# Two-layer mixer with windowed attention, gMLP, Fourier heads and a gated FFN

A Trainium2 kernel in raw Bass, and a series of changes to it. Each change is traced through the code, then its result is given.

The kernel keeps the residual stream `X` in SBUF and runs `DEPTH` layers in a loop on every engine, each layer being normalisation, input projection, gMLP, Fourier and windowed-attention heads, output projection and a gated FFN. The sync engine loads weights into six slots, where `WR[s]` shares its bytes with `WL[s]`; the Scalar engine makes the high part and the GPSIMD engine the low part, and the Tensor engine multiplies with `split3`. Matmul results land in eight PSUM banks `B[0]` to `B[7]`, which the Scalar and Vector engines read out or add into `X`. Many SBUF regions are reused over time, for example `VN` by weight slots 4 and 5 and `UV` by `BIAS`. All order between engines comes from hand-written semaphore counts, with initial credits such as `GU_CREDIT` and `DN_CREDIT` for the first trip of a loop.

## The inputs

The reference program's inputs, by name, type and shape:

~~~text
x: float32 [1, 1024, 1024]
norm_mix_g: float32 [2, 1024]
w_in: float32 [2, 1024, 2304]
rpb: float32 [2, 8, 15, 31]
gmlp_ln_g: float32 [2, 256]
gmlp_ln_b: float32 [2, 256]
w_spatial: float32 [2, 4, 128, 128]
b_spatial: float32 [2, 4, 128]
head_norm_g: float32 [2, 1024]
w_out: float32 [2, 1024, 1024]
norm_ffn_g: float32 [2, 1024]
w_gate: float32 [2, 1024, 2816]
w_up: float32 [2, 1024, 2816]
w_down: float32 [2, 2816, 1024]
final_norm_g: float32 [1024]
~~~

## The kernel

This version passes the check below. Parts that the changes do not touch are left out, as marked.

~~~python
from contextlib import ExitStack
import numpy as np
import concourse.bass as bass
from concourse import mybir
F32 = mybir.dt.float32
F32R = mybir.dt.float32r
F16 = mybir.dt.float16
ALU = mybir.AluOpType
ACT = mybir.ActivationFunctionType
AX_X = mybir.AxisListType.X
P = 128
D, S, DEPTH = 1024, 1024, 2
KT_D = D // P
HALF = 512
DH = 64
HA = D // (2 * DH)
HB = D // (4 * DH)
WA, WB = HA * DH, HB * DH
IN_W = 3 * WA + 2 * WB + WB
FF = -(-8 * D // (3 * 256)) * 256
FT = FF // P
NI = FT // 2
EPS = 1e-6
GW = 64
GROWS = S // GW
KH, KW = 8, 16
QR, QC = 8, 16
KR, KC = 12, 32
NKEY = KR * KC
NJ = GW // QC
BAND = [min(max(QC * j - KW // 2, 0), GW - KC) for j in range(NJ)]
BR, BC = 16, 48
BCOL = [BAND[j] - QC * j + QC for j in range(NJ)]
NEG = (-30528.0, 32768.0)
PROJ_SLOT = [p % 4 for p in range(18)]
OUT_SLOT = [4, 5, 0, 1, 2, 3, 4, 5]
PER_SLOT = [sum(s == t for t in PROJ_SLOT + OUT_SLOT) + NI for s in range(6)]
def nth_in_slot(seq, p, before=()):
    return sum(t == seq[p] for t in list(before) + list(seq[:p]))
GROUP_END = {3: 8, 7: 16, 11: 24, 15: 32, 17: 40, 21: 8, 25: 16}
ALL_SLOT = PROJ_SLOT + OUT_SLOT
USED = [sum(s == t and p not in GROUP_END for p, t in enumerate(ALL_SLOT)) for s in range(6)]
FFN_FIRST = [sum(s == t for t in PROJ_SLOT + OUT_SLOT) for s in range(6)]
OUT_ORDER = [4, 5, 6, 7, 0, 1, 2, 3]
SIL_CREDIT, GATED_CREDIT, SPLIT_CREDIT, ADD_CREDIT = 2, 2, 2, 20
GU_CREDIT, DN_CREDIT = 8, 16
FFT_STEPS = 13
ADDS = 16 * NI
KB = 1024
BASE = 16512
AT = dict(
    X=0, HH=32, HL=64,
    Q=96, K=112, AH=96, AL=104, SIL=112, TT=116,
    VN=128, UV=144, XC=160, BIAS=144, SQB=144,
    SQ=144, R=152, TN=156,
    Z=32, EO=40, MB=64, MC=72,
    AB=168, VB0=176, VB1=168, TW=184, MASK=184, L=190, PT=194.5, OT=197.5,
)
SLOT_AT = [168, 176, 184, 192, 128, 136]
def build(nc, x, win, wout, wg, wu, wd, bias, wsp, bsp, lng, lnb, gmix, ghead, gffn, gfin,
          tw, bd, onehot, mask, ident, out):
    ctx = ExitStack()
    with ctx:
        def at(name, kb, shape, dt=F32):
            return nc.alloc_sbuf_tensor_at(name, shape, dt, offset=BASE + int(kb * KB))
        X = at("x_res", AT["X"], [P, KT_D, S])
        HH = at("h_hi", AT["HH"], [P, KT_D, S], F32R)
        HL = at("h_lo", AT["HL"], [P, KT_D, S], F32R)
        QT = at("q_t", AT["Q"], [P, WA // P, S])
        KT = at("k_t", AT["K"], [P, WA // P, S])
        VN = at("v_tok", AT["VN"], [P, S // P, WA])
        UV = at("uv_tok", AT["UV"], [P, S // P, 2 * WB])
        XC = at("xc_tok", AT["XC"], [P, S // P, WB])
        BIAS = at("bias_rel", AT["BIAS"], [P, HA, BR, BC])
        SQB = at("mb_sq", AT["SQB"], [P, 32, DH])
        SQ = at("x_sq", AT["SQ"], [P, 4, HALF])
        R = at("rstd_bc", AT["R"], [P, 2, HALF])
        TN = at("x_normed", AT["TN"], [P, 2, HALF])
        Z = at("dft8", AT["Z"], [P, 8, WB])
        EO = at("dft8_even_odd", AT["EO"], [P, 8, WB])
        MB = at("mix_gate", AT["MB"], [P, 8, WB])
        MC = at("mix_fourier", AT["MC"], [P, 8, WB])
        AB = at("dft_t", AT["AB"], [P, 8, 256])
        VB = [at("v_band0", AT["VB0"], [P, 4, WA]), at("v_band1", AT["VB1"], [P, 4, WA])]
        TW = at("twiddle", AT["TW"], [P, 8, 2, 256])
        MASK = at("mask", AT["MASK"], [24, 2 * NJ, NKEY], F16)
        L = at("logits", AT["L"], [P, 3, NKEY])
        PT = at("probs_t", AT["PT"], [P, 2, NKEY])
        OT = at("att_tok", AT["OT"], [P, HA, DH])
        AH = at("act_hi", AT["AH"], [P, 2, S], F32R)
        AL = at("act_lo", AT["AL"], [P, 2, S], F32R)
        SIL = at("silu_g", AT["SIL"], [P, 2, HALF])
        TT = at("gated", AT["TT"], [P, 2, HALF])
        WH = [at(f"w_hi{s}", SLOT_AT[s], [P, 1024], F32R) for s in range(6)]
        WL = [at(f"w_lo{s}", SLOT_AT[s] + 4, [P, 1024], F32R) for s in range(6)]
        WR = [at(f"w_raw{s}", SLOT_AT[s] + 4, [P, 1024]) for s in range(6)]
        OUTS = at("out_t", AT["HH"], [P, KT_D, S])
        small = [200 * KB]
        def keep(name, shape, dt=F32):
            size = int(np.prod(shape[1:])) * (2 if dt == F16 else 4)
            t = nc.alloc_sbuf_tensor_at(name, shape, dt, offset=BASE + small[0])
            small[0] += -(-size // 32) * 32
            return t
        IDENT = keep("ident", [P, P])
        ONES = keep("ones", [P, P])
        BD = keep("channel_dft", [P, 2, P])
        ONEHOT = keep("onehot", [24, P], F16)
        WSP = keep("w_spatial_t", [P, HB, P])
        LNG = keep("ln_g", [P, WB])
        LNB = keep("ln_b", [P, WB])
        BSP = keep("b_spatial", [P, HB])
        GM = keep("g_mix", [P, KT_D])
        GH = keep("g_head", [P, KT_D])
        GF = keep("g_ffn", [P, KT_D])
        GO = keep("g_final", [P, KT_D])
        NHALF = keep("minus_half", [P, 32])
        ST = keep("bn_stats", [P, 8, 6])
        MV = keep("mean_var", [P, 8, 2])
        LR = keep("ln_rstd", [P, 8])
        SS = keep("head_ss", [P, 32])
        SR = keep("head_rstd", [P, 32])
        NM = keep("minus_max", [P, 4])
        SUM = keep("exp_sum", [P, 2, HA])
        RS = keep("exp_sum_inv", [P, HA])
        assert BASE + small[0] <= 229368
        B = [ctx.enter_context(nc.psum_tensor(f"bank{i}", [P, HALF], F32)) for i in range(8)]
        def sem(name):
            return ctx.enter_context(nc.semaphore(name))
        x_landed = [sem(f"x_landed{k}") for k in range(KT_D)]
        const_landed = sem("const_landed")
        layer_landed = sem("layer_landed")
        tw_landed, bias_landed, mask_landed = sem("tw_landed"), sem("bias_landed"), sem("mask_landed")
        vb_landed = [sem("vb_landed0"), sem("vb_landed1")]
        w_landed = [sem(f"w_landed{s}") for s in range(6)]
        w_hi = [sem(f"w_hi{s}") for s in range(6)]
        w_ready = [sem(f"w_ready{s}") for s in range(6)]
        w_used = [sem(f"w_used{s}") for s in range(6)]
        memsets = sem("memsets")
        dve_passed, sp_passed = sem("dve_passed"), sem("sp_passed")
        class Norm:
            def __init__(self, name):
                self.sq, self.ssq, self.v, self.r, self.t, self.hi, self.lo = (
                    sem(f"{name}_{x}") for x in ("sq", "ssq", "v", "r", "t", "hi", "lo"))
        n_mix, n_ffn, n_fin = Norm("nm"), Norm("nf"), Norm("no")
        acc_full, ev_act, ev_dve = sem("acc_full"), sem("ev_act"), sem("ev_dve")
        ln_stat, ln_var, ln_rstd, ln_step = sem("ln_stat"), sem("ln_var"), sem("ln_rstd"), sem("ln_step")
        sp_full, mb_made = sem("sp_full"), sem("mb_made")
        fft_step = sem("fft_step")
        dft_full, ab_made, cd_full, cd_done, mc_made = (
            sem("dft_full"), sem("ab_made"), sem("cd_full"), sem("cd_done"), sem("mc_made"))
        hs_sq, hs_red, hs_var, hs_rstd, hs_norm = (
            sem("hs_sq"), sem("hs_red"), sem("hs_var"), sem("hs_rstd"), sem("hs_norm"))
        bt_full, bt_hi, bt_lo = sem("bt_full"), sem("bt_hi"), sem("bt_lo")
        s_full, l_made, p_made, pt_full, pt_made, pv_done = (
            sem("s_full"), sem("l_made"), sem("p_made"), sem("pt_full"), sem("pt_made"), sem("pv_done"))
        o_inv, o_made, o_sq, o_red, o_var, o_rstd, o_norm = (
            sem("o_inv"), sem("o_made"), sem("o_sq"), sem("o_red"), sem("o_var"), sem("o_rstd"), sem("o_norm"))
        ot_full, ot_hi, ot_lo = sem("ot_full"), sem("ot_hi"), sem("ot_lo")
        out_full, out_added = sem("out_full"), sem("out_added")
        gu_full, sil_made, gated, a_hi, a_lo, dn_full, dn_added = (
            sem("gu_full"), sem("sil_made"), sem("gated"), sem("a_hi"), sem("a_lo"), sem("dn_full"),
            sem("dn_added"))
        out_ready, stored = sem("out_ready"), sem("stored")
        block = ctx.enter_context(nc.Block())
        def half(h):
            return slice(h * HALF, (h + 1) * HALF)
        def grid(ap):
            return ap.rearrange("p (r c) -> p r c", c=GW)
        MIX_TILES = [(k, h) for k in range(KT_D) for h in range(2)]
        FFN_TILES = [(k, h) for h in range(2) for k in range(KT_D)]
        def x_ready(e, l, k, h):
            e.wait_ge(x_landed[k], 16)
            e.wait_ge(dn_added, l * ADDS + (8 * h + k + 1 + ADD_CREDIT - 16))
        def x_mixed(e, l, k, h):
            e.wait_ge(out_added, l * 16 + (2 * k + h + 1))
        def qk_out(g, b):
            if g:
                return KT[:, b // 2, half(b % 2)]
            return QT[:, b // 2, :].rearrange("p (j h r c) -> p h r j c", j=NJ, h=2, c=QC)[:, b % 2]
        def qk_in(g, b):
            return B[b][:, :] if g else B[b][:, :].rearrange("p (r j c) -> p r j c", j=NJ, c=QC)
        def batch_out(t, b):
            k, q = 4 + b // 2, b % 2
            if b < 4:
                return t[:, k, half(q)]
            return t[:, k, :].rearrange("p (c a) -> p a c", a=8)[:, 4 * q:4 * q + 4, :]
        def batch_in(b):
            bank = B[6 + b % 2][:, :]
            return bank if b < 4 else bank.rearrange("p (a c) -> p a c", a=4)
        def tile_out(t, tile, k):
            j, rr = divmod(tile, 2)
            return grid(t[:, k, :])[:, QR * rr:QR * (rr + 1), QC * j:QC * (j + 1)]
        def tile_in(tile, k):
            return B[6 + tile % 2][:, k * P:(k + 1) * P].rearrange("p (r c) -> p r c", c=QC)
        @block.sync
        def _(sp):
            for k in range(KT_D):
                sp.dma_start(X[:, k, :], x[k]).then_inc(x_landed[k], 16)
            for dst, src in ((ONEHOT, onehot), (GO, gfin)):
                sp.dma_start(dst[:, :], src).then_inc(const_landed, 16)
            sp.dma_start(IDENT[:, :], ident).then_inc(const_landed, 16)
            sp.dma_start(BD[:, :, :], bd).then_inc(const_landed, 16)
            def passed():
                sp.sem_inc(sp_passed, 1)
            with sp.Fori(0, DEPTH) as l:
                sp.dma_start(GM[:, :], gmix[l]).then_inc(layer_landed, 16)
                sp.dma_start(GH[:, :], ghead[l]).then_inc(layer_landed, 16)
                sp.dma_start(GF[:, :], gffn[l]).then_inc(layer_landed, 16)
                sp.dma_start(LNG[:, :], lng[l]).then_inc(layer_landed, 16)
                sp.dma_start(LNB[:, :], lnb[l]).then_inc(layer_landed, 16)
                sp.dma_start(BSP[:, :], bsp[l]).then_inc(layer_landed, 16)
                sp.dma_start(WSP[:, :, :], wsp[l]).then_inc(layer_landed, 16)
                def wait_released(p):
                    passed()
                    s = ALL_SLOT[p]
                    if p not in GROUP_END:
                        nth = sum(ALL_SLOT[o] == s and o not in GROUP_END for o in range(p + 1))
                        sp.wait_ge(w_used[s], l * USED[s] + nth)
                    elif p < 18:
                        sp.wait_ge(acc_full, l * 40 + GROUP_END[p])
                    else:
                        sp.wait_ge(out_full, l * 16 + GROUP_END[p])
                def slot_free(p):
                    before = [o for o in range(p) if ALL_SLOT[o] == ALL_SLOT[p]]
                    if before:
                        wait_released(before[-1])
                    else:
                        sp.wait_ge(gu_full, l * (8 * NI) + GU_CREDIT)
                        passed()
                        sp.wait_ge(dn_full, l * (16 * NI) + DN_CREDIT)
                    passed()
                    return ALL_SLOT[p]
                for p in range(18):
                    s = slot_free(p)
                    if p < 16:
                        g, kk = p // 4, 2 * (p % 4)
                        src = win[l, kk:kk + 2, :, g * 512:(g + 1) * 512].rearrange("k p n -> p k n")
                        dst = WR[s][:, :].rearrange("p (k n) -> p k n", k=2)
                    else:
                        kk = 4 * (p - 16)
                        src = win[l, kk:kk + 4, :, 2048:2304].rearrange("k p n -> p k n")
                        dst = WR[s][:, :].rearrange("p (k n) -> p k n", k=4)
                    sp.dma_start(dst, src).then_inc(w_landed[s], 16)
                wait_released(14)
                wait_released(15)
                passed()
                sp.dma_start(TW[:, :, :, :], tw).then_inc(tw_landed, 16)
                passed()
                sp.wait_ge(ev_act, l * 28 + 12)
                passed()
                sp.wait_ge(ev_dve, l * 12 + 12)
                wait_released(17)
                def load_band(j):
                    for row in range(GROWS):
                        p0 = (row % 2) * GW + BAND[j]
                        q0 = (row % 4) * KC
                        sp.dma_start(VB[j % 2][q0:q0 + KC, row // 4, :],
                                     VN[p0:p0 + KC, row // 2, :]).then_inc(vb_landed[j % 2], 16)
                passed()
                load_band(0)
                sp.wait_ge(hs_red, l * 2 + 1)
                passed()
                sp.wait_ge(fft_step, l * FFT_STEPS + 2)
                passed()
                sp.dma_start(BIAS[:, :, :, :], bias[l]).then_inc(bias_landed, 16)
                sp.wait_ge(cd_full, l * 2 + 2)
                passed()
                sp.dma_start(MASK[:, :, :], mask).then_inc(mask_landed, 16)
                passed()
                load_band(1)
                sp.wait_ge(pv_done, l * 64 + 16)
                passed()
                load_band(2)
                sp.wait_ge(pv_done, l * 64 + 32)
                passed()
                load_band(3)
                for j in (0, 1):
                    sp.wait_ge(vb_landed[j], (l + 1) * 2 * GROWS * 16)
                    passed()
                for p in range(8):
                    s = slot_free(18 + p)
                    if p == 2:
                        sp.wait_ge(pv_done, l * 64 + 64)
                        passed()
                        sp.wait_ge(ot_full, l * 8 + 8)
                        passed()
                    g, kk = p // 4, OUT_ORDER[2 * (p % 4)]
                    sp.dma_start(WR[s][:, :].rearrange("p (k n) -> p k n", k=2),
                                 wout[l, kk:kk + 2, :, g * 512:(g + 1) * 512].rearrange("k p n -> p k n"))\
                      .then_inc(w_landed[s], 16)
                with sp.Fori(0, NI) as i:
                    for s in range(6):
                        wait_released((20, 21, 22, 23, 24, 25)[s])
                        passed()
                        if s < 4:
                            sp.wait_ge(gu_full, (l * NI + i) * 8 + (2 * s + 2 - 8 + GU_CREDIT))
                        else:
                            sp.wait_ge(dn_full, (l * NI + i) * 16 + DN_CREDIT)
                        passed()
                        src = (wg[l, 2 * i + s // 2] if s in (0, 2) else
                               wu[l, 2 * i + s // 2] if s in (1, 3) else wd[l, 2 * i + (s - 4)])
                        sp.dma_start(WR[s][:, :], src).then_inc(w_landed[s], 16)
            for h in range(2):
                for k in range(KT_D):
                    sp.wait_ge(out_ready, h * KT_D + k + 1)
# ... lines 306 to 313 left out
                def split_lo(s, nth):
                    pool.wait_ge(w_hi[s], nth)
                    nc.gpsimd.tensor_tensor(WL[s][:, :], WR[s][:, :], WH[s][:, :], ALU.subtract)\
                        .then_inc(w_ready[s], 1)
# ... lines 318 to 335 left out
        def _(act):
            act.sem_inc(sil_made, SIL_CREDIT)
            act.sem_inc(a_hi, SPLIT_CREDIT)
            def norm_squares(n, l, ready):
                for i in range(16):
                    h, k = divmod(i, KT_D)
                    ready(act, k, h)
                    if i >= 4:
                        act.wait_ge(n.ssq, l * 16 + i - 3)
                    nc.scalar.activation(SQ[:, i % 4, :], X[:, k, half(h)], ACT.Square).then_inc(n.sq, 1)
                for h in range(2):
                    act.wait_ge(n.v, l * 4 + 2 * h + 2)
                    nc.scalar.activation(R[:, h, :], R[:, h, :], ACT.Sqrt).then_inc(n.r, 1)
            def norm_hi(n, l, tiles):
                for i, (k, h) in enumerate(tiles):
                    act.wait_ge(n.t, l * 16 + i + 1)
                    nc.scalar.activation(HH[:, k, half(h)], TN[:, i % 2, :], ACT.Copy).then_inc(n.hi, 1)
            def split_hi(s, nth):
                act.wait_ge(w_landed[s], nth * 16)
                nc.scalar.activation(WH[s][:, :], WR[s][:, :], ACT.Copy).then_inc(w_hi[s], 1)
            with act.Fori(0, DEPTH) as l:
                def proj_hi(p):
                    if p < 18:
                        s = PROJ_SLOT[p]
                        split_hi(s, l * PER_SLOT[s] + nth_in_slot(PROJ_SLOT, p) + 1)
# ... lines 361 to 395 left out
                    nc.scalar.activation(AB[:, 2 * b:2 * b + 2, :], B[b][:, :], ACT.Copy).then_inc(ab_made, 1)
                act.wait_ge(cd_full, l * 2 + 2)
                for b in range(4):
                    nc.scalar.activation(MC[:, 2 * b:2 * b + 2, :], B[4 + b][:, :], ACT.Copy).then_inc(mc_made, 1)
                act.wait_ge(mc_made, l * 4 + 4)
                nc.scalar.activation(EO[:, :, :], MC[:, :, :], ACT.Square).then_inc(hs_sq, 1)
                for t in range(72):
                    if t < 64:
                        act.wait_ge(l_made, l * 64 + t + 1)
                        if t >= 16 and t % 8 == 0:
                            act.wait_ge(o_inv, l * 8 + t // 8 - 1)
                        nc.scalar.activation(L[:, t % 3, :], L[:, t % 3, :], ACT.Exp, scale=-1.0,
                                             bias=NM[:, t % 4:t % 4 + 1],
                                             accum_out=SUM[:, (t // 8) % 2, t % 8:t % 8 + 1]).then_inc(p_made, 1)
                    if t < 8:
                        k = 4 + t // 2
                        act.wait_ge(bt_full, l * 8 + t + 1)
                        nc.scalar.activation(batch_out(HH, t), batch_in(t), ACT.Copy,
                                             scale=GH[:, k:k + 1]).then_inc(bt_hi, 1)
                    tile, ph = divmod(t - 8, 8)
                    if t >= 10 and ph == 2:
                        act.wait_ge(o_made, l * 8 + tile + 1)
                        if tile < 2:
                            act.wait_ge(bt_lo, l * 8 + 7 + tile)
                        else:
                            act.wait_ge(ot_lo, l * 32 + 4 * (tile - 1))
                        nc.scalar.activation(B[6 + tile % 2][:, :].rearrange("p (h d) -> p h d", d=DH), OT[:, :, :],
                                             ACT.Square).then_inc(o_sq, 1)
                    if t >= 14 and ph == 6:
                        act.wait_ge(ot_full, l * 8 + tile + 1)
                        for k in range(4):
                            nc.scalar.activation(tile_out(HH, tile, k), tile_in(tile, k), ACT.Copy,
                                                 scale=GH[:, k:k + 1]).then_inc(ot_hi, 1)
                for p in range(8):
                    s = OUT_SLOT[p]
                    split_hi(s, l * PER_SLOT[s] + nth_in_slot(OUT_SLOT, p, PROJ_SLOT) + 1)
                norm_squares(n_ffn, l, lambda e, k, h: x_mixed(e, l, k, h))
                norm_hi(n_ffn, l, FFN_TILES)
                with act.Fori(0, NI) as i:
                    F = (l * NI + i) * 4
                    for s in range(4):
                        split_hi(s, l * PER_SLOT[s] + i + (FFN_FIRST[s] + 1))
                    def silu(f, h):
                        act.wait_ge(gu_full, (l * NI + i) * 8 + (4 * f + h + 1 + GU_CREDIT))
                        act.wait_ge(gated, F + (2 * f + h - 1 + GATED_CREDIT))
                        nc.scalar.activation(SIL[:, h, :], B[h][:, :], ACT.Silu).then_inc(sil_made, 1)
                    def gated_hi(f, h):
                        act.wait_ge(gated, F + (2 * f + h + 1 + GATED_CREDIT))
                        nc.scalar.activation(AH[:, f, half(h)], TT[:, h, :], ACT.Copy).then_inc(a_hi, 1)
# ... lines 445 to 457 left out
        def _(dve):
# ... lines 459 to 461 left out
            def norm_var(n, l):
                for h in range(2):
                    dve.wait_ge(n.ssq, l * 16 + 8 * h + 8)
                    nc.vector.tensor_scalar(R[:, h, :], B[h][:, :], 1.0 / D, EPS, ALU.mult, ALU.add).then_inc(n.v, 1)
                    dve.wait_ge(n.v, l * 4 + 2 * h + 1)
                    nc.vector.reciprocal(R[:, h, :], R[:, h, :]).then_inc(n.v, 1)
            def norm_split(n, l, g, tiles):
                def lo(i):
                    k, h = tiles[i]
                    dve.wait_ge(n.hi, l * 16 + i + 1)
                    nc.vector.tensor_tensor(HL[:, k, half(h)], TN[:, i % 2, :], HH[:, k, half(h)],
                                            ALU.subtract).then_inc(n.lo, 1)
                for i, (k, h) in enumerate(tiles):
                    if i < 2:
                        dve.wait_ge(n.r, l * 2 + (tiles[i][1] if tiles[1][1] else 0) + 1)
                    if h == 1 and not tiles[1][1]:
                        dve.wait_ge(n.r, l * 2 + 2)
# ... lines 479 to 485 left out
            with dve.Fori(0, DEPTH) as l:
                dve.wait_ge(layer_landed, (l + 1) * (7 * 16))
                norm_var(n_mix, l)
                norm_split(n_mix, l, GM, MIX_TILES)
                for g in range(3):
                    for b in range(1, 8, 2):
                        dve.wait_ge(acc_full, l * 40 + g * 8 + b + 1)
                        if g < 2:
                            nc.vector.tensor_scalar(qk_out(g, b), qk_in(g, b),
                                                    (DH ** -0.5, 1.0)[g], None, ALU.mult).then_inc(ev_dve, 1)
                        else:
                            nc.vector.tensor_copy(VN[:, b, :], B[b][:, :]).then_inc(ev_dve, 1)
                for b in range(8):
                    dve.wait_ge(ev_act, l * 28 + 12 + b + 1)
                    nc.vector.bn_stats(ST[:, b, :], UV[:, b, WB:2 * WB]).then_inc(ln_stat, 1)
                    dve.wait_ge(ln_stat, l * 16 + 2 * b + 1)
                    dve.sem_inc(dve_passed, 1)
                    nc.vector.bn_aggr(MV[:, b, :], ST[:, b, :]).then_inc(ln_stat, 1)
                dve.wait_ge(ln_stat, l * 16 + 16)
                nc.vector.tensor_scalar(LR[:, :], MV[:, :, 1], EPS, None, ALU.add).then_inc(ln_var, 1)
                dve.wait_ge(ln_rstd, l + 1)
                for b in range(8):
                    nc.vector.tensor_scalar(UV[:, b, WB:2 * WB], UV[:, b, WB:2 * WB], MV[:, b, 0:1], LR[:, b:b + 1],
# ... lines 509 to 518 left out
                def fft(ins, wait=False):
                    ins.then_inc(fft_step, 1)
                    step[0] += 1
                    if wait:
                        dve.wait_ge(fft_step, l * FFT_STEPS + step[0])
# ... lines 524 to 526 left out
                T = AB
# ... lines 528 to 546 left out
                def head_norm(n, m, sq):
                    dve.wait_ge(hs_sq, l * 2 + n + 1)
                    if n:
                        dve.wait_ge(hs_rstd, l * 2 + n)
                    nc.vector.tensor_reduce(SS[:, :], sq, AX_X, ALU.add).then_inc(hs_red, 1)
                    dve.wait_ge(hs_red, l * 2 + n + 1)
                    nc.vector.tensor_scalar(SS[:, :], SS[:, :], 1.0 / DH, EPS, ALU.mult, ALU.add).then_inc(hs_var, 1)
                def head_scale(n, m):
                    dve.wait_ge(hs_rstd, l * 2 + n + 1)
                    v = m[:, :, :].rearrange("p n (h d) -> p (n h) d", d=DH)
                    nc.vector.tensor_tensor(v, v, SR[:, :].rearrange("p (g a) -> p g a", a=1)
                                            .to_broadcast([P, 32, DH]), ALU.mult).then_inc(hs_norm, 1)
# ... lines 559 to 562 left out
                for t in range(72):
                    if t == 0:
                        dve.wait_ge(bias_landed, (l + 1) * 16)
                    if t < 64:
                        j, rr, h = t // 16, (t // 8) % 2, t % 8
                        dve.wait_ge(s_full, l * 64 + t + 1)
                        if t >= 3:
                            dve.wait_ge(pt_full, l * 64 + t - 2)
                        dve.sem_inc(dve_passed, 1)
                        r0, c0 = 4 * (1 - rr), BCOL[j]
                        nc.vector.tensor_tensor_reduce(
                            L[:, t % 3, :].rearrange("p (r c) -> p r c", c=KC),
                            B[t % 2][:, 0:NKEY].rearrange("p (r c) -> p r c", c=KC),
                            BIAS[:, h, r0:r0 + KR, c0:c0 + KC], -1.0, 3e38, ALU.add, ALU.min,
                            NM[:, t % 4:t % 4 + 1]).then_inc(l_made, 1)
                    if 1 <= t <= 64:
                        u = t - 1
                        dve.wait_ge(pt_full, l * 64 + u + 1)
                        if u >= 2:
                            dve.wait_ge(pv_done, l * 64 + u - 1)
                        nc.vector.tensor_copy(PT[:, u % 2, :], B[2 + u % 2][:, 0:NKEY]).then_inc(pt_made, 1)
                    if t == 2:
                        head_scale(1, MC)
                    if 1 <= t <= 8:
# ... lines 587 to 589 left out
                        nc.vector.scalar_tensor_tensor(out=batch_out(HL, b), in0=batch_in(b), scalar=GH[:, k:k + 1],
                                                       in1=batch_out(HH, b), op0=ALU.mult,
                                                       op1=ALU.subtract).then_inc(bt_lo, 1)
                    tile, ph = divmod(t - 8, 8)
                    if t >= 10 and ph == 2:
                        dve.wait_ge(p_made, l * 64 + 8 * tile + 8)
                        nc.vector.reciprocal(RS[:, :], SUM[:, tile % 2, :]).then_inc(o_inv, 1)
# ... lines 597 to 625 left out
                for g in range(2):
                    for b in range(8):
                        k, h = 4 * g + b // 2, b % 2
                        dve.wait_ge(out_full, l * 16 + g * 8 + b + 1)
                        nc.vector.tensor_tensor(X[:, k, half(h)], B[b][:, :], X[:, k, half(h)],
                                                ALU.add).then_inc(out_added, 1)
                norm_var(n_ffn, l)
                norm_split(n_ffn, l, GF, FFN_TILES)
                with dve.Fori(0, NI) as i:
                    F = (l * NI + i) * 4
# ... lines 636 to 646 left out
                    for n in range(16):
                        h, k = divmod(n, 8)
                        dve.wait_ge(dn_full, (l * NI + i) * 16 + (n + 1 + DN_CREDIT))
                        nc.vector.tensor_tensor(X[:, k, half(h)], B[4 + n % 4][:, :], X[:, k, half(h)], ALU.add)\
# ... lines 651 to 659 left out
        def _(pe):
            pe.sem_inc(gu_full, GU_CREDIT)
            pe.sem_inc(dn_full, DN_CREDIT)
            pe.wait_ge(memsets, 2)
            pe.wait_ge(const_landed, 4 * 16)
            def norm_sum(n, l):
                for i in range(16):
                    h, k = divmod(i, KT_D)
                    if n is n_ffn and k == 0:
                        pe.wait_ge(out_added, l * 16 + 8 + h + 1)
                    pe.wait_ge(n.sq, l * 16 + i + 1)
                    nc.tensor.matmul(B[h][:, :], ONES[:, :], SQ[:, i % 4, :], start=(k == 0), stop=(k == KT_D - 1))\
                        .then_inc(n.ssq, 1)
            def split3(bank, lh, ll, rh, rl, start, stop):
                nc.tensor.matmul(bank, lh, rh, start=start, stop=False)
                nc.tensor.matmul(bank, lh, rl, start=False, stop=False)
                return nc.tensor.matmul(bank, ll, rh, start=False, stop=stop)
            with pe.Fori(0, DEPTH) as l:
                norm_sum(n_mix, l)
                def wait_piece(seq, p, before=()):
                    s = seq[p]
                    pe.wait_ge(w_ready[s], l * PER_SLOT[s] + nth_in_slot(seq, p, before) + 1)
                    return s
                def bank_free(g, b):
                    if 1 <= g <= 3:
                        if b % 2 == 0:
                            pe.wait_ge(ev_act, l * 28 + (g - 1) * 4 + b // 2 + 1)
                        else:
                            pe.wait_ge(ev_dve, l * 12 + (g - 1) * 4 + b // 2 + 1)
                    elif g == 4:
                        pe.wait_ge(ev_act, l * 28 + 12 + b + 1)
                for g in range(5):
                    per = 2 if g < 4 else 4
                    n = 512 if g < 4 else WB
                    for k in range(KT_D):
                        p = 4 * g + k // per
                        s = wait_piece(PROJ_SLOT, p) if k % per == 0 else PROJ_SLOT[p]
                        wh = WH[s][:, (k % per) * n:(k % per + 1) * n]
                        wl = WL[s][:, (k % per) * n:(k % per + 1) * n]
# ... lines 699 to 713 left out
                        if k % per == per - 1 and p not in GROUP_END:
                            mm.then_inc(w_used[s], 1)
                pe.wait_ge(layer_landed, (l + 1) * (7 * 16))
                pe.wait_ge(ln_step, l * 10 + 10)
                for h in range(HB):
# ... lines 719 to 722 left out
                def position_dft(f, banks):
                    m = slice(f * P, (f + 1) * P)
                    for a in range(8):
                        bank = B[banks + a // 2][:, (a % 2) * 256:(a % 2 + 1) * 256]
                        zr, zi = min(a, 8 - a), 4 + min(a, 8 - a)
                        both = a not in (0, 4)
                        mm = nc.tensor.matmul(bank, Z[:, zr, m], TW[:, a, 0, :], start=True, stop=not both)
                        if both:
                            mm = nc.tensor.matmul(bank, Z[:, zi, m], TW[:, a, 1, :], start=False, stop=True)
                        if a % 2:
                            mm.then_inc(dft_full, 1)
                def channel_dft(f):
                    for a in range(8):
                        pe.wait_ge(ab_made, l * 8 + 4 * f + a // 2 + 1)
                        bank = B[4 + a // 2][:, (a % 2) * 256 + f * P:(a % 2) * 256 + (f + 1) * P]
                        nc.tensor.matmul(bank, AB[:, a, 0:P], BD[:, 0, :], start=True, stop=False)
                        mm = nc.tensor.matmul(bank, AB[:, a, P:2 * P], BD[:, 1, :], start=False, stop=True)
                    mm.then_inc(cd_full, 1)
# ... lines 741 to 762 left out
                def turn_probs(t):
                    pe.wait_ge(p_made, l * 64 + t + 1)
                    if t >= 2:
                        pe.wait_ge(pt_made, l * 64 + t - 1)
                    for n in range(3):
                        mm = nc.tensor.transpose(B[2 + t % 2][:, n * P:(n + 1) * P], L[:, t % 3, n * P:(n + 1) * P],
                                                 IDENT[:, :])
                    mm.then_inc(pt_full, 1)
# ... lines 771 to 785 left out
                def turn_batch(b):
                    pe.wait_ge(hs_norm, l * 2 + b // 4 + 1)
                    if b < 2:
                        pe.wait_ge(mc_made, l * 4 + 4)
                    else:
                        pe.wait_ge(bt_lo, l * 8 + b - 1)
                    src = (MB, MC)[b // 4]
                    f, q = divmod(b % 4, 2)
                    for n in range(4):
                        mm = nc.tensor.transpose(B[6 + b % 2][:, n * P:(n + 1) * P],
                                                 src[:, 4 * q + n, f * P:(f + 1) * P], IDENT[:, :])
                    mm.then_inc(bt_full, 1)
# ... lines 798 to 816 left out
                for g in range(2):
                    for n, k in enumerate(OUT_ORDER):
                        p = 4 * g + n // 2
                        s = wait_piece(OUT_SLOT, p, PROJ_SLOT) if n % 2 == 0 else OUT_SLOT[p]
                        if g == 0 and n == 0:
                            pe.wait_ge(ot_lo, l * 32 + 32)
                        for b in range(8):
                            if n == 0 and g == 1:
                                pe.wait_ge(out_added, l * 16 + b + 1)
                            m, h = slice((n % 2) * 512 + b // 2 * P, (n % 2) * 512 + (b // 2 + 1) * P), half(b % 2)
                            mm = split3(B[b][:, :], WH[s][:, m], WL[s][:, m], HH[:, k, h], HL[:, k, h],
# ... lines 828 to 833 left out
                with pe.Fori(0, NI) as i:
                    F = (l * NI + i) * 4
                    for f in range(2):
                        for g in range(2):
                            s = 2 * f + g
                            pe.wait_ge(w_ready[s], l * PER_SLOT[s] + i + (FFN_FIRST[s] + 1))
                            for h in range(2):
                                pe.wait_ge(gated if g else sil_made, F + (2 * f + h - 1 + GATED_CREDIT))
                                for k in range(KT_D):
                                    if f == 0 and g == 0:
                                        pe.wait_ge(n_ffn.lo, l * 16 + (h * KT_D + k + 1))
                                    m = slice(k * P, (k + 1) * P)
                                    mm = split3(B[2 * g + h][:, :], WH[s][:, m], WL[s][:, m],
# ... lines 847 to 861 left out
def constants():
    b = np.arange(P)[:, None, None]
    a = np.arange(8)[None, :, None]
    c = np.arange(P)[None, None, :]
    th = 2 * np.pi * (b * (a + 8 * c) % S) / S
    sign = np.where(np.arange(8) > 4, -1.0, 1.0)[None, :, None]
    tw = np.stack([np.concatenate([np.cos(th), -np.sin(th)], 2),
                   np.concatenate([np.sin(th), np.cos(th)], 2) * sign], 2)
    f = np.arange(P)
    same = f[:, None] // DH == f[None, :] // DH
    ph = 2 * np.pi * ((f[:, None] % DH) * (f[None, :] % DH) % DH) / DH
    scale = (S * DH) ** -0.5
    bd = np.stack([np.cos(ph) * same * scale, np.sin(ph) * same * scale], 1)
    onehot = np.zeros((24, P), np.float32)
    qr, qc = np.divmod(np.arange(P), QC)
    onehot[qr, np.arange(P)] = NEG[1]
    onehot[8 + qc, np.arange(P)] = NEG[1]
    mask = np.zeros((24, 2, NJ, KR, KC), np.float32)
    for rr in range(2):
        key = 4 * rr + np.arange(KR)
        for q in range(QR):
            first = min(max(QR * rr + q - KH // 2, 0), GROWS - KH)
            mask[q, rr, :, (key < first) | (key >= first + KH), :] = NEG[0]
    for j in range(NJ):
        key = BAND[j] + np.arange(KC)
        for q in range(QC):
            first = min(max(QC * j + q - KW // 2, 0), GW - KW)
            mask[8 + q, :, j, :, (key < first) | (key >= first + KW)] = NEG[0]
    return dict(tw=tw.astype(np.float32), bd=bd.astype(np.float32), ident=np.eye(P, dtype=np.float32),
                onehot=onehot.astype(np.float16),
                mask=mask.reshape(24, 2 * NJ, NKEY).astype(np.float16))
def features(g):
    return np.ascontiguousarray(np.swapaxes(g.reshape(g.shape[:-1] + (KT_D, P)), -1, -2))
def lay_out(x, norm_mix_g, w_in, rpb, gmlp_ln_g, gmlp_ln_b, w_spatial, b_spatial, head_norm_g, w_out,
            norm_ffn_g, w_gate, w_up, w_down, final_norm_g):
    ff = (DEPTH, KT_D, P, FT, P)
    pad = np.pad(rpb, ((0, 0), (0, 0), (4, 4), (16, 16)))
    qr, qc = np.divmod(np.arange(P), QC)
    rows = np.arange(BR)[None, :] - qr[:, None] + 7
    cols = np.arange(BC)[None, :] - qc[:, None] + 15
    bias = pad[:, :, rows[:, :, None], cols[:, None, :]]
    return dict(
        x=np.ascontiguousarray(x[0].T).reshape(KT_D, P, S),
        win=w_in.reshape(DEPTH, KT_D, P, IN_W), wout=w_out.reshape(DEPTH, KT_D, P, D),
        wg=np.ascontiguousarray(w_gate.reshape(ff).transpose(0, 3, 2, 1, 4)).reshape(DEPTH, FT, P, D),
        wu=np.ascontiguousarray(w_up.reshape(ff).transpose(0, 3, 2, 1, 4)).reshape(DEPTH, FT, P, D),
        wd=w_down.reshape(DEPTH, FT, P, D),
        bias=np.ascontiguousarray(bias.transpose(0, 2, 1, 3, 4)),
        wsp=np.ascontiguousarray(w_spatial.transpose(0, 3, 1, 2)),
        bsp=np.ascontiguousarray(b_spatial.transpose(0, 2, 1)),
        lng=np.ascontiguousarray(np.broadcast_to(gmlp_ln_g[:, None], (DEPTH, P, WB))),
        lnb=np.ascontiguousarray(np.broadcast_to(gmlp_ln_b[:, None], (DEPTH, P, WB))),
        gmix=features(norm_mix_g), ghead=features(head_norm_g), gffn=features(norm_ffn_g),
        gfin=features(final_norm_g), **constants())
def kernel(**inputs):
    import concourse.bacc as bacc
    from concourse.bass_utils import run_bass_kernel_spmd
    nc = bacc.Bacc("TRN2", target_bir_lowering=False, num_devices=1)
    arrays = lay_out(**{k: np.asarray(v) for k, v in inputs.items()})
    args = {n: nc.dram_tensor(f"in_{n}", a.shape, mybir.dt.from_np(a.dtype), kind="ExternalInput").ap()
            for n, a in arrays.items()}
    args["out"] = nc.dram_tensor("out_t_dram", (KT_D, P, S), F32, kind="ExternalOutput").ap()
    build(nc, **args)
    got = run_bass_kernel_spmd(nc, [{f"in_{n}": a for n, a in arrays.items()}], core_ids=[0])
    return np.ascontiguousarray(got.results[0]["out_t_dram"].reshape(D, S).T)[None]
~~~

## The check

Each version is built for the chip and then run in the instruction-level simulator with its race detector on. The run must end, and the outputs must be finite and agree with the reference within bounds. A version can fail by a data race (a PSUM bank conflict among them), a semaphore race, a deadlock, NaN or inf, wrong values, a read of memory that it has not written, or a refusal by the build. The simulator fills memory that was never written with NaN and refuses most reads of bytes that still belong to an earlier tile.

## Change 1, to the kernel above

~~~diff
--- before.py
+++ after.py
@@ -4,7 +4,7 @@
 from concourse import mybir
 F32 = mybir.dt.float32
 F32R = mybir.dt.float32r
-F16 = mybir.dt.float16
+BF16 = mybir.dt.bfloat16
 ALU = mybir.AluOpType
 ACT = mybir.ActivationFunctionType
 AX_X = mybir.AxisListType.X
@@ -31,7 +31,7 @@
 BAND = [min(max(QC * j - KW // 2, 0), GW - KC) for j in range(NJ)]
 BR, BC = 16, 48
 BCOL = [BAND[j] - QC * j + QC for j in range(NJ)]
-NEG = (-30528.0, 32768.0)
+NEG = -1e9
 PROJ_SLOT = [p % 4 for p in range(18)]
 OUT_SLOT = [4, 5, 0, 1, 2, 3, 4, 5]
 PER_SLOT = [sum(s == t for t in PROJ_SLOT + OUT_SLOT) + NI for s in range(6)]
@@ -83,7 +83,7 @@
         AB = at("dft_t", AT["AB"], [P, 8, 256])
         VB = [at("v_band0", AT["VB0"], [P, 4, WA]), at("v_band1", AT["VB1"], [P, 4, WA])]
         TW = at("twiddle", AT["TW"], [P, 8, 2, 256])
-        MASK = at("mask", AT["MASK"], [24, 2 * NJ, NKEY], F16)
+        MASK = at("mask", AT["MASK"], [24, 2 * NJ, NKEY], BF16)
         L = at("logits", AT["L"], [P, 3, NKEY])
         PT = at("probs_t", AT["PT"], [P, 2, NKEY])
         OT = at("att_tok", AT["OT"], [P, HA, DH])
@@ -97,14 +97,14 @@
         OUTS = at("out_t", AT["HH"], [P, KT_D, S])
         small = [200 * KB]
         def keep(name, shape, dt=F32):
-            size = int(np.prod(shape[1:])) * (2 if dt == F16 else 4)
+            size = int(np.prod(shape[1:])) * (2 if dt == BF16 else 4)
             t = nc.alloc_sbuf_tensor_at(name, shape, dt, offset=BASE + small[0])
             small[0] += -(-size // 32) * 32
             return t
         IDENT = keep("ident", [P, P])
         ONES = keep("ones", [P, P])
         BD = keep("channel_dft", [P, 2, P])
-        ONEHOT = keep("onehot", [24, P], F16)
+        ONEHOT = keep("onehot", [24, P], BF16)
         WSP = keep("w_spatial_t", [P, HB, P])
         LNG = keep("ln_g", [P, WB])
         LNB = keep("ln_b", [P, WB])
@@ -665,8 +665,6 @@
             def norm_sum(n, l):
                 for i in range(16):
                     h, k = divmod(i, KT_D)
-                    if n is n_ffn and k == 0:
-                        pe.wait_ge(out_added, l * 16 + 8 + h + 1)
                     pe.wait_ge(n.sq, l * 16 + i + 1)
                     nc.tensor.matmul(B[h][:, :], ONES[:, :], SQ[:, i % 4, :], start=(k == 0), stop=(k == KT_D - 1))\
                         .then_inc(n.ssq, 1)
@@ -874,22 +872,23 @@
     bd = np.stack([np.cos(ph) * same * scale, np.sin(ph) * same * scale], 1)
     onehot = np.zeros((24, P), np.float32)
     qr, qc = np.divmod(np.arange(P), QC)
-    onehot[qr, np.arange(P)] = NEG[1]
-    onehot[8 + qc, np.arange(P)] = NEG[1]
+    onehot[qr, np.arange(P)] = 1
+    onehot[8 + qc, np.arange(P)] = 1
     mask = np.zeros((24, 2, NJ, KR, KC), np.float32)
     for rr in range(2):
         key = 4 * rr + np.arange(KR)
         for q in range(QR):
             first = min(max(QR * rr + q - KH // 2, 0), GROWS - KH)
-            mask[q, rr, :, (key < first) | (key >= first + KH), :] = NEG[0]
+            mask[q, rr, :, (key < first) | (key >= first + KH), :] = NEG
     for j in range(NJ):
         key = BAND[j] + np.arange(KC)
         for q in range(QC):
             first = min(max(QC * j + q - KW // 2, 0), GW - KW)
-            mask[8 + q, :, j, :, (key < first) | (key >= first + KW)] = NEG[0]
+            mask[8 + q, :, j, :, (key < first) | (key >= first + KW)] = NEG
+    import ml_dtypes
     return dict(tw=tw.astype(np.float32), bd=bd.astype(np.float32), ident=np.eye(P, dtype=np.float32),
-                onehot=onehot.astype(np.float16),
-                mask=mask.reshape(24, 2 * NJ, NKEY).astype(np.float16))
+                onehot=onehot.astype(ml_dtypes.bfloat16),
+                mask=mask.reshape(24, 2 * NJ, NKEY).astype(ml_dtypes.bfloat16))
 def features(g):
     return np.ascontiguousarray(np.swapaxes(g.reshape(g.shape[:-1] + (KT_D, P)), -1, -2))
 def lay_out(x, norm_mix_g, w_in, rpb, gmlp_ln_g, gmlp_ln_b, w_spatial, b_spatial, head_norm_g, w_out,
~~~

The change stores `MASK` and `ONEHOT` in bfloat16 with `NEG` as -1e9 against ones, and removes the `out_added` wait from `norm_sum` for `n_ffn`. Two things are to be checked: whether the bfloat16 mask product still drives every excluded key's weight to zero, and whether `B[0]` and `B[1]` have been added into `X` before `norm_sum` overwrites them.

Each column of `ONEHOT` now holds 1 at rows `qr` and `8 + qc`, and `MASK` holds -1e9 in one or both of those rows at excluded keys, so the product at an excluded key is about -1e9 or -2e9. Bfloat16 has fp32's exponent range, so -1e9 survives to within one percent, and the exponential that far below the row maximum is 0. The mask holds.

The Vector engine's second add on `B[0]`, with `g == 1` and `b == 0`, makes the ninth `out_added` of the layer. In its projection loop the Tensor engine waits for `l * 16 + b + 1`, which ends at 8. `norm_sum` then waits only for `n.sq`, and through `x_mixed` squares 0 to 3 ask for `out_added` 1, 3, 5 and 7. None reaches 9.

`B[1]` is covered, because square 7 asks for 15 and stands ahead of square 8. For `B[0]`, the matmul with `start=(k == 0)` may write while the add still reads. The Trainium skill (PSUM — Partial Sum Buffer) calls this a bank collision that the hardware does not arbitrate.

Verdict: it fails with a data race.

Result: the version failed with a data race.

~~~text
PsumBankConflict: PSUM bank conflict (core 0): PE WRITE(bank0) and the earlier DVE READ(bank0) both use PSUM bank 0, partitions 0-31, and nothing orders them: the earlier instruction is DVE instruction #379 and engine PE is only synchronized with DVE instructions through #378. Two engines may not access one 2048-byte PSUM bank within the same 32-partition quadrant at the same time, reads included and whether or not their bytes overlap (here partitions 0-127 on DVE and 0-127 on PE): the bank is one single-ported RAM per partition and the hardware does not arbitrate. On trn2 the NEFF runs to completion and NRT reports TRAINIUM_NC_ERROR_TYPE_PSUM_COLLISION (NRT_EXEC_COMPLETED_WITH_ERR, code 1004), a colliding read can return corrupted data and a colliding Activation or DVE write is mostly dropped; measured for every pairing of a PE write, an Activation read or write and a DVE read or write in one block, clean across quadrants and across banks. Order the two with a semaphore wait, or put them on different banks. (neuron-cc's scheduler fences such pairs, in a pass concourse does not run; Tile serializes the accesses to each PSUM bank.)
[cut]
~~~

## Change 2, to the kernel above

~~~diff
--- before.py
+++ after.py
@@ -4,7 +4,7 @@
 from concourse import mybir
 F32 = mybir.dt.float32
 F32R = mybir.dt.float32r
-F16 = mybir.dt.float16
+BF16 = mybir.dt.bfloat16
 ALU = mybir.AluOpType
 ACT = mybir.ActivationFunctionType
 AX_X = mybir.AxisListType.X
@@ -31,7 +31,7 @@
 BAND = [min(max(QC * j - KW // 2, 0), GW - KC) for j in range(NJ)]
 BR, BC = 16, 48
 BCOL = [BAND[j] - QC * j + QC for j in range(NJ)]
-NEG = (-30528.0, 32768.0)
+NEG = -1e9
 PROJ_SLOT = [p % 4 for p in range(18)]
 OUT_SLOT = [4, 5, 0, 1, 2, 3, 4, 5]
 PER_SLOT = [sum(s == t for t in PROJ_SLOT + OUT_SLOT) + NI for s in range(6)]
@@ -83,7 +83,7 @@
         AB = at("dft_t", AT["AB"], [P, 8, 256])
         VB = [at("v_band0", AT["VB0"], [P, 4, WA]), at("v_band1", AT["VB1"], [P, 4, WA])]
         TW = at("twiddle", AT["TW"], [P, 8, 2, 256])
-        MASK = at("mask", AT["MASK"], [24, 2 * NJ, NKEY], F16)
+        MASK = at("mask", AT["MASK"], [24, 2 * NJ, NKEY], BF16)
         L = at("logits", AT["L"], [P, 3, NKEY])
         PT = at("probs_t", AT["PT"], [P, 2, NKEY])
         OT = at("att_tok", AT["OT"], [P, HA, DH])
@@ -97,14 +97,14 @@
         OUTS = at("out_t", AT["HH"], [P, KT_D, S])
         small = [200 * KB]
         def keep(name, shape, dt=F32):
-            size = int(np.prod(shape[1:])) * (2 if dt == F16 else 4)
+            size = int(np.prod(shape[1:])) * (2 if dt == BF16 else 4)
             t = nc.alloc_sbuf_tensor_at(name, shape, dt, offset=BASE + small[0])
             small[0] += -(-size // 32) * 32
             return t
         IDENT = keep("ident", [P, P])
         ONES = keep("ones", [P, P])
         BD = keep("channel_dft", [P, 2, P])
-        ONEHOT = keep("onehot", [24, P], F16)
+        ONEHOT = keep("onehot", [24, P], BF16)
         WSP = keep("w_spatial_t", [P, HB, P])
         LNG = keep("ln_g", [P, WB])
         LNB = keep("ln_b", [P, WB])
@@ -296,7 +296,6 @@
                             sp.wait_ge(gu_full, (l * NI + i) * 8 + (2 * s + 2 - 8 + GU_CREDIT))
                         else:
                             sp.wait_ge(dn_full, (l * NI + i) * 16 + DN_CREDIT)
-                        passed()
                         src = (wg[l, 2 * i + s // 2] if s in (0, 2) else
                                wu[l, 2 * i + s // 2] if s in (1, 3) else wd[l, 2 * i + (s - 4)])
                         sp.dma_start(WR[s][:, :], src).then_inc(w_landed[s], 16)
@@ -498,8 +497,8 @@
                 for b in range(8):
                     dve.wait_ge(ev_act, l * 28 + 12 + b + 1)
                     nc.vector.bn_stats(ST[:, b, :], UV[:, b, WB:2 * WB]).then_inc(ln_stat, 1)
+                    dve.wait_ge(layer_landed, 16)
                     dve.wait_ge(ln_stat, l * 16 + 2 * b + 1)
-                    dve.sem_inc(dve_passed, 1)
                     nc.vector.bn_aggr(MV[:, b, :], ST[:, b, :]).then_inc(ln_stat, 1)
                 dve.wait_ge(ln_stat, l * 16 + 16)
                 nc.vector.tensor_scalar(LR[:, :], MV[:, :, 1], EPS, None, ALU.add).then_inc(ln_var, 1)
@@ -874,22 +873,23 @@
     bd = np.stack([np.cos(ph) * same * scale, np.sin(ph) * same * scale], 1)
     onehot = np.zeros((24, P), np.float32)
     qr, qc = np.divmod(np.arange(P), QC)
-    onehot[qr, np.arange(P)] = NEG[1]
-    onehot[8 + qc, np.arange(P)] = NEG[1]
+    onehot[qr, np.arange(P)] = 1
+    onehot[8 + qc, np.arange(P)] = 1
     mask = np.zeros((24, 2, NJ, KR, KC), np.float32)
     for rr in range(2):
         key = 4 * rr + np.arange(KR)
         for q in range(QR):
             first = min(max(QR * rr + q - KH // 2, 0), GROWS - KH)
-            mask[q, rr, :, (key < first) | (key >= first + KH), :] = NEG[0]
+            mask[q, rr, :, (key < first) | (key >= first + KH), :] = NEG
     for j in range(NJ):
         key = BAND[j] + np.arange(KC)
         for q in range(QC):
             first = min(max(QC * j + q - KW // 2, 0), GW - KW)
-            mask[8 + q, :, j, :, (key < first) | (key >= first + KW)] = NEG[0]
+            mask[8 + q, :, j, :, (key < first) | (key >= first + KW)] = NEG
+    import ml_dtypes
     return dict(tw=tw.astype(np.float32), bd=bd.astype(np.float32), ident=np.eye(P, dtype=np.float32),
-                onehot=onehot.astype(np.float16),
-                mask=mask.reshape(24, 2 * NJ, NKEY).astype(np.float16))
+                onehot=onehot.astype(ml_dtypes.bfloat16),
+                mask=mask.reshape(24, 2 * NJ, NKEY).astype(ml_dtypes.bfloat16))
 def features(g):
     return np.ascontiguousarray(np.swapaxes(g.reshape(g.shape[:-1] + (KT_D, P)), -1, -2))
 def lay_out(x, norm_mix_g, w_in, rpb, gmlp_ln_g, gmlp_ln_b, w_spatial, b_spatial, head_norm_g, w_out,
~~~

The change stores `MASK` and `ONEHOT` in bfloat16 with a single `NEG`, drops `passed()` before the FFN weight loads, and replaces a `dve_passed` increment with a `layer_landed` wait. Two things are to be checked: whether each FFN load into `WR[s]` still starts only after its `gu_full` or `dn_full` wait, and whether `bn_aggr` still reads `ST` only after `bn_stats` has written it.

`passed()` is one `sp.sem_inc(sp_passed, 1)` and waits for nothing. Each FFN load still stands behind its `sp.wait_ge`, which runs on the issuing sequencer before dispatch. With a credit of 8, slots 0 to 3 wait for `gu_full` at (l * NI + i) * 8 + 2 * s + 2, the count after both halves of slot `s` in the preceding iteration. Slots 4 and 5 wait for 16 * (l * NI + i) + 16 with a credit of 16, so for all 16 preceding down-projection results. At `i` = 0 `wait_released` does the guarding. `WR[s]` is free in every case.

`bn_stats` carries `.then_inc(ln_stat, 1)`, and earlier blocks account for 2 * b increments, so `l * 16 + 2 * b + 1` needs this very `bn_stats`. The new wait for `layer_landed` at 16 adds nothing, since the layer opened by waiting for `(l + 1) * (7 * 16)`.

`MASK` still takes 8 * 384 * 2 bytes, 6 KB, ending where `L` begins. An excluded key gets about -1e9 or lower, so its weight is 0.

Verdict: it passes the check.

Result: the version passed the check.

## Change 3, on top of change 2

~~~diff
--- before.py
+++ after.py
@@ -136,7 +136,6 @@
         w_ready = [sem(f"w_ready{s}") for s in range(6)]
         w_used = [sem(f"w_used{s}") for s in range(6)]
         memsets = sem("memsets")
-        dve_passed, sp_passed = sem("dve_passed"), sem("sp_passed")
         class Norm:
             def __init__(self, name):
                 self.sq, self.ssq, self.v, self.r, self.t, self.hi, self.lo = (
@@ -200,8 +199,8 @@
                 sp.dma_start(dst[:, :], src).then_inc(const_landed, 16)
             sp.dma_start(IDENT[:, :], ident).then_inc(const_landed, 16)
             sp.dma_start(BD[:, :, :], bd).then_inc(const_landed, 16)
-            def passed():
-                sp.sem_inc(sp_passed, 1)
+            def before_address():
+                sp.wait_ge(const_landed, 16)
             with sp.Fori(0, DEPTH) as l:
                 sp.dma_start(GM[:, :], gmix[l]).then_inc(layer_landed, 16)
                 sp.dma_start(GH[:, :], ghead[l]).then_inc(layer_landed, 16)
@@ -211,7 +210,6 @@
                 sp.dma_start(BSP[:, :], bsp[l]).then_inc(layer_landed, 16)
                 sp.dma_start(WSP[:, :, :], wsp[l]).then_inc(layer_landed, 16)
                 def wait_released(p):
-                    passed()
                     s = ALL_SLOT[p]
                     if p not in GROUP_END:
                         nth = sum(ALL_SLOT[o] == s and o not in GROUP_END for o in range(p + 1))
@@ -226,9 +224,8 @@
                         wait_released(before[-1])
                     else:
                         sp.wait_ge(gu_full, l * (8 * NI) + GU_CREDIT)
-                        passed()
                         sp.wait_ge(dn_full, l * (16 * NI) + DN_CREDIT)
-                    passed()
+                    before_address()
                     return ALL_SLOT[p]
                 for p in range(18):
                     s = slot_free(p)
@@ -243,11 +240,8 @@
                     sp.dma_start(dst, src).then_inc(w_landed[s], 16)
                 wait_released(14)
                 wait_released(15)
-                passed()
                 sp.dma_start(TW[:, :, :, :], tw).then_inc(tw_landed, 16)
-                passed()
                 sp.wait_ge(ev_act, l * 28 + 12)
-                passed()
                 sp.wait_ge(ev_dve, l * 12 + 12)
                 wait_released(17)
                 def load_band(j):
@@ -256,34 +250,26 @@
                         q0 = (row % 4) * KC
                         sp.dma_start(VB[j % 2][q0:q0 + KC, row // 4, :],
                                      VN[p0:p0 + KC, row // 2, :]).then_inc(vb_landed[j % 2], 16)
-                passed()
                 load_band(0)
                 sp.wait_ge(hs_red, l * 2 + 1)
-                passed()
                 sp.wait_ge(fft_step, l * FFT_STEPS + 2)
-                passed()
+                before_address()
                 sp.dma_start(BIAS[:, :, :, :], bias[l]).then_inc(bias_landed, 16)
                 sp.wait_ge(cd_full, l * 2 + 2)
-                passed()
                 sp.dma_start(MASK[:, :, :], mask).then_inc(mask_landed, 16)
-                passed()
                 load_band(1)
                 sp.wait_ge(pv_done, l * 64 + 16)
-                passed()
                 load_band(2)
                 sp.wait_ge(pv_done, l * 64 + 32)
-                passed()
                 load_band(3)
                 for j in (0, 1):
                     sp.wait_ge(vb_landed[j], (l + 1) * 2 * GROWS * 16)
-                    passed()
                 for p in range(8):
                     s = slot_free(18 + p)
                     if p == 2:
                         sp.wait_ge(pv_done, l * 64 + 64)
-                        passed()
                         sp.wait_ge(ot_full, l * 8 + 8)
-                        passed()
+                        before_address()
                     g, kk = p // 4, OUT_ORDER[2 * (p % 4)]
                     sp.dma_start(WR[s][:, :].rearrange("p (k n) -> p k n", k=2),
                                  wout[l, kk:kk + 2, :, g * 512:(g + 1) * 512].rearrange("k p n -> p k n"))\
@@ -291,11 +277,11 @@
                 with sp.Fori(0, NI) as i:
                     for s in range(6):
                         wait_released((20, 21, 22, 23, 24, 25)[s])
-                        passed()
                         if s < 4:
                             sp.wait_ge(gu_full, (l * NI + i) * 8 + (2 * s + 2 - 8 + GU_CREDIT))
                         else:
                             sp.wait_ge(dn_full, (l * NI + i) * 16 + DN_CREDIT)
+                        before_address()
                         src = (wg[l, 2 * i + s // 2] if s in (0, 2) else
                                wu[l, 2 * i + s // 2] if s in (1, 3) else wd[l, 2 * i + (s - 4)])
                         sp.dma_start(WR[s][:, :], src).then_inc(w_landed[s], 16)
@@ -497,8 +483,8 @@
                 for b in range(8):
                     dve.wait_ge(ev_act, l * 28 + 12 + b + 1)
                     nc.vector.bn_stats(ST[:, b, :], UV[:, b, WB:2 * WB]).then_inc(ln_stat, 1)
+                    dve.wait_ge(ln_stat, l * 16 + 2 * b + 1)
                     dve.wait_ge(layer_landed, 16)
-                    dve.wait_ge(ln_stat, l * 16 + 2 * b + 1)
                     nc.vector.bn_aggr(MV[:, b, :], ST[:, b, :]).then_inc(ln_stat, 1)
                 dve.wait_ge(ln_stat, l * 16 + 16)
                 nc.vector.tensor_scalar(LR[:, :], MV[:, :, 1], EPS, None, ALU.add).then_inc(ln_var, 1)
@@ -567,7 +553,7 @@
                         dve.wait_ge(s_full, l * 64 + t + 1)
                         if t >= 3:
                             dve.wait_ge(pt_full, l * 64 + t - 2)
-                        dve.sem_inc(dve_passed, 1)
+                        dve.wait_ge(bias_landed, 16)
                         r0, c0 = 4 * (1 - rr), BCOL[j]
                         nc.vector.tensor_tensor_reduce(
                             L[:, t % 3, :].rearrange("p (r c) -> p r c", c=KC),
@@ -664,8 +650,6 @@
             def norm_sum(n, l):
                 for i in range(16):
                     h, k = divmod(i, KT_D)
-                    if n is n_ffn and k == 0:
-                        pe.wait_ge(out_added, l * 16 + 8 + h + 1)
                     pe.wait_ge(n.sq, l * 16 + i + 1)
                     nc.tensor.matmul(B[h][:, :], ONES[:, :], SQ[:, i % 4, :], start=(k == 0), stop=(k == KT_D - 1))\
                         .then_inc(n.ssq, 1)
~~~

The change removes `sp_passed` and `dve_passed`, puts constant waits at some of their places, and drops the `out_added` wait from `norm_sum` for `n_ffn`. Two things are to be checked: whether `B[0]` and `B[1]` have been added into `X` before `norm_sum` overwrites them, and whether `before_address()`, waiting for `const_landed` at 16, keeps each following DMA behind the waits before it.

The add with `g == 1`, `b == 0` makes the ninth `out_added` of a layer, and the Tensor engine's projection loop waits only up to 8. `norm_sum` now starts on `n.sq` alone, whose first square asks through `x_mixed` for 1, so nothing orders its write of `B[0]` behind that read. `B[1]` is covered, because square 7 asks for 15. The `B[0]` fault is real, but it lies after layer 0's output projection, which needs weights that sync has yet to load.

Sync's waits stand before each `sp.dma_start` on its own sequencer, so they still gate it. The added wait is the trouble: `ONEHOT`, `GO`, `IDENT` and `BD` each add 16 to `const_landed`, 64 in all, and sync has awaited none of them when `slot_free(0)` calls `before_address()`. Its `gu_full` and `dn_full` waits are met by the Tensor engine's opening credits. The Trainium skill (DMA: Bandwidth & Descriptors) says completion is not FIFO, so the count of 16 can come from the first of the four DMAs or from later ones, the last included.

This semaphore race precedes every weight load, so it is met first. The `win` load uses none of the four constants, so a chip would not be harmed by it.

Verdict: it fails with a semaphore race.

Result: the version failed with a semaphore race.

~~~text
SemaphoreRace: SP (I-6439) waits for semaphore $108 const_landed >= 16, which can be met by SP (I-129) (incremented it to 16) and also by SP (I-132) (incremented it to 64): on hardware the wait may pass after either.
~~~
